# A change to a kernel

A Trainium2 kernel in Tile. Each change is traced through the code before it is run; then its result is given, and at the end why.

## The inputs

From the reference program:

~~~python
D_MODEL = 1024
BATCH = 1
SEQ = 512
DEPTH = 1
PLE_DIM = 256
MOBA_HEADS = 8
MOBA_HEAD_DIM = D_MODEL // 16
MOBA_WIDTH = MOBA_HEADS * MOBA_HEAD_DIM
MOBA_BLOCK = 256
MOBA_TOPK = 3
MOBA_Q_CHUNK = 64
RET_HEADS = 4
RET_HEAD_DIM = D_MODEL // 8
RET_WIDTH = RET_HEADS * RET_HEAD_DIM
RET_CHUNK = 256
MIX_WIDTH = MOBA_WIDTH + RET_WIDTH
IN_PROJ_WIDTH = 3 * MOBA_WIDTH + 4 * RET_WIDTH
SEQ_PAD_MULTIPLE = 256
D_FF = 2816
CONV_WIDTH = 3
RMS_EPS = 1e-6
GN_EPS = 1e-5
kernel_name = "hymba_moba_retnet_convffn_ple"
_drawn_inputs = setup_inputs
def setup_inputs(seed: int = 0) -> dict:
    key = jax.random.key(seed)
    ks = jax.random.split(key, 17)
    f32 = jnp.float32
    def nrm(k, shape, scale):
        return jax.random.normal(k, shape, f32) * scale
    def gain(k, shape):
        return 1.0 + 0.02 * jax.random.normal(k, shape, f32)
    return {
        "x": nrm(ks[0], (BATCH, SEQ, D_MODEL), 1.0),
        "p": nrm(ks[1], (DEPTH, BATCH, SEQ, PLE_DIM), 1.0),
        "attn_norm": gain(ks[2], (DEPTH, D_MODEL)),
        "w_in": nrm(ks[3], (DEPTH, D_MODEL, IN_PROJ_WIDTH), D_MODEL ** -0.5),
        "ret_norm": gain(ks[4], (DEPTH, RET_WIDTH)),
        "w_out": nrm(ks[5], (DEPTH, MIX_WIDTH, D_MODEL), MIX_WIDTH ** -0.5),
        "ffn_norm": gain(ks[6], (DEPTH, D_MODEL)),
        "w_up": nrm(ks[7], (DEPTH, D_MODEL, D_FF), D_MODEL ** -0.5),
        "w_gate": nrm(ks[8], (DEPTH, D_MODEL, D_FF), D_MODEL ** -0.5),
        "conv_w": nrm(ks[9], (DEPTH, CONV_WIDTH, D_FF), CONV_WIDTH ** -0.5),
        "conv_b": nrm(ks[10], (DEPTH, D_FF), 0.01),
        "w_down": nrm(ks[11], (DEPTH, D_FF, D_MODEL), D_FF ** -0.5),
        "ple_norm": gain(ks[12], (DEPTH, D_MODEL)),
        "w_ple": nrm(ks[13], (DEPTH, PLE_DIM, D_MODEL), PLE_DIM ** -0.5),
        "w_ple_gate": nrm(ks[14], (DEPTH, D_MODEL, D_MODEL), D_MODEL ** -0.5),
        "final_norm": gain(ks[15], (D_MODEL,)),
    }
def setup_inputs(seed=0):
    import zlib
    import numpy as np
    out = dict(_drawn_inputs(seed))
    spreads = {}
    factors = {'attn_norm': 3.098,
     'ret_norm': 7.192,
     'ffn_norm': 10.718,
     'conv_b': 31.787,
     'ple_norm': 200.0,
     'final_norm': 23.374,
     'p': 6.569,
     'w_ple': 6.536,
     'w_ple_gate': 8.0}
    for name, (base, spread) in spreads.items():
        noise = np.random.default_rng([zlib.crc32(name.encode()), seed]).standard_normal(out[name].shape)
        drawn = base * np.exp(spread * noise) if base else spread * noise
        out[name] = __import__('jax').numpy.asarray(drawn.astype(out[name].dtype))
    for name, factor in factors.items():
        out[name] = (out[name] * factor).astype(out[name].dtype)
    return out
~~~

## The kernel

This version passes the check below. Parts that the changes do not touch are left out, as marked.

~~~python
from contextlib import ExitStack
import numpy as np
import concourse.bass as bass
import concourse.tile as tile
from concourse import mybir
from concourse.masks import make_identity
from concourse._compat import with_exitstack
F32 = mybir.dt.float32
F32R = mybir.dt.float32r
I32 = mybir.dt.int32
AF = mybir.ActivationFunctionType
ALU = mybir.AluOpType
AX = mybir.AxisListType
P = 128
T = 512
D = 1024
NT = T // P
ND = D // P
HM = 8
DH = 64
MW = HM * DH
HR = 4
DR = 128
RW = HR * DR
F = 2816
NF = F // P
PLE = 256
# ... lines 28 to 34 stand in the diff
                        conv_w, conv_b, w_down, ple_norm, w_ple, w_ple_gate, final_norm, decay, out):
    nc = tc.nc
    x, p, w_in, w_out, w_up, w_gate, w_down, w_ple, w_ple_gate = (
        x[0], p[0, 0], w_in[0], w_out[0], w_up[0], w_gate[0], w_down[0], w_ple[0], w_ple_gate[0])
    out = out[0]
    const = ctx.enter_context(tc.tile_pool(name="const", bufs=1))
# ... lines 41 to 46 stand in the diff
        n_of[s] = n_of.get(s, 0) + 1
# ... lines 48 to 66 stand in the diff
        hi = hi_of(src, s, scale=g)
        lo = h2k(s + "l", F32R)
        nc.vector.scalar_tensor_tensor(lo, src, g, f(hi), op0=ALU.mult, op1=ALU.subtract)
        return hi, lo
    def mm3(acc, a, b, first, last):
        nc.tensor.matmul(acc, a[0], b[0], start=first, stop=False)
        nc.tensor.matmul(acc, a[0], b[1], start=False, stop=False)
        nc.tensor.matmul(acc, a[1], b[0], start=False, stop=last)
    jobs, parts, ready, pindex = [], [], {}, {}
    def add_job(load, shape, keys, heaped=False):
# ... lines 77 to 83 stand in the diff
                runs = [(0, len(c0s))]
            else:
                runs = [(j, 1) for j in range(len(c0s))]
            for j, n in runs:
                nc.sync.dma_start(raw[:, :, j * per:(j + n) * per],
                                  src[k0 * P:(k0 + nk) * P, c0s[j]:c0s[j] + n * per].rearrange("(k p) c -> p k c", p=P))
        add_job(load, (nk, len(c0s) * per, per), keys)
    def w_rows(keys, src, k0, c0, heaped=False):
        def load(raw):
# ... lines 93 to 102 stand in the diff
            issued[0] += 1
    def last_of(engine):
# ... lines 105 to 116 stand in the diff
                hi, lo = (wpool.tile([P, 1024], F32R, tag=tag, name=nm(tag), bufs=3)[:, :n * c].rearrange(
                    "p (k c) -> p k c", k=n) for tag in ("wh", "wl"))
                nc.scalar.activation(hi, part, AF.Copy)
                aside = key[0] in ("mv", "rq", "rk", "rg", "mq", "mk", "out") and key not in (("mv", 0), ("mv", 1))
                (nc.gpsimd if aside else nc.vector).tensor_tensor(lo, part, f(hi), op=ALU.subtract)
                ready[key] = (hi, lo)
            halved[0] += 1
    def need(key, ahead=1):
        prepare(pindex[key] + 1 + ahead)
        return ready.pop(key)
    QK = {"mq": 0, "mk": MW, "mv": 2 * MW, "rq": 3 * MW, "rk": 3 * MW + RW, "rv": 3 * MW + 2 * RW,
          "rg": 3 * MW + 3 * RW}
    for k in range(2):
        w_rows([("mv", 2 * k), ("mv", 2 * k + 1)], w_in, 4 * k, QK["mv"])
    feature_tiles = [(n, h) for h in range(HR) for n in ("rq", "rk", "rg")]
    feature_tiles += [(n, h) for h in range(HR) for n in ("mq", "mk")]
    for i in range(0, len(feature_tiles), 2):
        two = feature_tiles[i:i + 2]
        w_cols(two, w_in, 0, ND, [QK[n] + P * h for n, h in two])
        if i >= 16:
            w_cols([("out", 1, i // 2 - 8)], w_out, 4, 4, [256 * (i // 2 - 8)], 256)
    w_cols([("out", 1, 2), ("out", 1, 3)], w_out, 4, 4, [512, 768], 256)
    for g in range(2):
        w_cols([("out", 0, 2 * g), ("out", 0, 2 * g + 1)], w_out, 0, 4, [512 * g, 512 * g + 256], 256)
# ... lines 141 to 148 stand in the diff
                    w_rows([("pg", 0, 4 * (g - 2) + j) for j in range(4)], w_ple_gate, 4 * (g - 2), 0, True)
                w_cols([("down", h, kc, 2 * g), ("down", h, kc, 2 * g + 1)], w_down, f0 + kc * nf // 2, nf // 2,
                       [256 * g, 256 * g + P])
    for k in range(2):
        w_rows([("pg", 1, 4 * k + j) for j in range(4)], w_ple_gate, 4 * k, T, True)
    ident = const.tile([P, P], F32, name="ident")
    make_identity(nc, ident)
    xn, vraw = [], []
    grow = const.tile([ND, P], F32, name="grow")
    nc.gpsimd.dma_start(grow, attn_norm[0].rearrange("(r c) -> r c", c=P))
    for k in range(ND):
        t = h2k("xn")
        nc.sync.dma_start(t.rearrange("p (t c) -> p t c", t=NT),
                          x[:, k * P:(k + 1) * P].rearrange("(t p) c -> p t c", p=P))
        xn.append(t)
        t = h2k("vraw")
        nc.sync.dma_start(t, w_in[k * P:(k + 1) * P, QK["rv"]:QK["rv"] + RW])
        vraw.append(t)
    ones = const.tile([P, 1], F32, name="ones")
    nc.vector.memset(ones, 1.0)
    blank = h2k("blank", F32R)
    nc.vector.memset(f(blank), 0.0)
    warm = ps("warm")
    for i in range(6):
        nc.tensor.matmul(warm, blank[:, :P], blank, start=True, stop=True)
    nc.scalar.activation(blank[:, :P], f(blank[:, :P]), AF.Copy)
    vrow = const.tile([V_ROWS, P], F32, name="vrow")
    for r, a in ((V_FFN, ffn_norm), (V_PLE, ple_norm), (V_RET, ret_norm)):
        v = a[0].rearrange("(r c) -> r c", c=P)
        nc.sync.dma_start(vrow[r:r + v.shape[0], :], v)
    nc.sync.dma_start(vrow[V_CW:V_CB, :], conv_w[0].rearrange("j (r c) -> (j r) c", c=P))
    nc.sync.dma_start(vrow[V_CB:V_ROWS, :], conv_b[0].rearrange("(r c) -> r c", c=P))
    fetch(2)
    gv_ps = ps("gv")
    nc.tensor.transpose(gv_ps[:, :ND], grow, ident[:ND, :ND])
    gv = const.tile([P, ND], F32, name="gv")
    nc.vector.tensor_copy(gv, gv_ps[:, :ND])
    def rsqrt(total, n, scale, eps, s):
        v = sm(s + "v", n)
        nc.vector.tensor_scalar(v, total, scale, eps, op0=ALU.mult, op1=ALU.add)
        return rsqrt_of(v, n, s)
    def rsqrt_of(v, n, s):
# ... lines 191 to 193 left out
        nc.vector.tensor_scalar(half, v, -0.5, None, op0=ALU.mult)
        y0 = sm(s + "y", n, I32)
        nc.vector.tensor_scalar(y0, sh, -1.0, float(0x5F3759DF), op0=ALU.mult, op1=ALU.add)
        y = y0.bitcast(F32)
        for i in range(3):
            t = sm(s + "t", n)
            if n == 1:
                nc.vector.scalar_tensor_tensor(t, y, half, y, op0=ALU.mult, op1=ALU.mult)
            else:
                nc.vector.tensor_tensor(t, y, y, op=ALU.mult)
                nc.vector.tensor_tensor(t, t, half, op=ALU.mult)
            y2 = sm(s + "y", n)
            nc.vector.scalar_tensor_tensor(y2, t, 1.5, y, op0=ALU.add, op1=ALU.mult)
            y = y2
        return y
    def row_of(y, s):
        r = ps(s)
        for t in range(NT):
            nc.tensor.transpose(r[:, t * P:(t + 1) * P], y[:, t:t + 1].to_broadcast([P, P]), ident)
        return r
    def column_sums(sq, s):
        r = ps(s)
        for t in range(NT):
            nc.tensor.matmul(r[:, t:t + 1], sq[:, t * P:(t + 1) * P], ones, start=True, stop=True)
        return r[:, :NT]
    xT, h1 = [], []
    ss = const.tile([P, ND, NT], F32, name="ss")
    def enter(k):
        tp = ps("xt")
        for t in range(NT):
# ... lines 224 to 234 stand in the diff
        return wh, wl
    def sum_squares(k):
        sq = h2k("sq")
        nc.gpsimd.tensor_tensor(sq, xn[k], xn[k], op=ALU.mult)
        nc.vector.tensor_reduce(ss[:, k, :], sq.rearrange("p (t c) -> p t c", t=NT), axis=AX.X, op=ALU.add)
    def token_tile(k, t):
        return h1[k][0][:, t * P:(t + 1) * P], h1[k][1][:, t * P:(t + 1) * P]
    rv_acc = [ps("rv") for _ in range(NT)]
    w_next = enter(0)
    for k in range(ND):
        w = w_next
        if k + 1 < ND:
            w_next = enter(k + 1)
        if k + 2 == ND:
            with tc.issue_after(last_of(mybir.EngineType.Activation)), tc.issue_after(last_of(mybir.EngineType.DVE)):
                prepare(2)
        for t in range(NT):
            mm3(rv_acc[t], token_tile(k, t), w, k == 0, k == ND - 1)
        sum_squares(k)
    tot = sm("tot")
    nc.vector.tensor_reduce(tot, ss.rearrange("p k t -> p t k"), axis=AX.X, op=ALU.add)
    r1 = const.tile([P, NT], F32, name="r1")
    nc.vector.tensor_copy(r1, rsqrt(tot, NT, 1.0 / D, RMS_EPS, "r1"))
    vec_ps = ps("vec")
    nc.tensor.transpose(vec_ps[:, :V_ROWS], vrow, ident[:V_ROWS, :V_ROWS])
    vec = const.tile([P, V_ROWS], F32, name="vec")
    nc.scalar.activation(vec, vec_ps[:, :V_ROWS], AF.Copy)
    def g_of(row):
        return vec[:, row:row + 1]
    base = h2k("base")
    nc.gpsimd.iota(base, pattern=[[1, T]], base=-384, channel_multiplier=-1, allow_small_or_imprecise_dtypes=True)
    nc.gpsimd.affine_select(base, base, pattern=[[-1, T]], base=384, channel_multiplier=1,
                            compare_op=ALU.is_ge, fill=NEG)
    mv_acc = []
    rv, mv = [], []
    for kk in range(4):
        w = need(("mv", kk))
        for t in range(NT):
            if kk == 0:
                mv_acc.append(ps("mv"))
            for k in (2 * kk, 2 * kk + 1):
                mm3(mv_acc[t], token_tile(k, t), (w[0][:, k % 2, :], w[1][:, k % 2, :]), k == 0, k == ND - 1)
        a = h2k("va")
        nc.scalar.activation(a, rv_acc[kk], AF.Copy, scale=r1[:, kk:kk + 1])
        mean = sm("vm")
        nc.vector.tensor_reduce(mean, a.rearrange("p (h e) -> p h e", h=HR), axis=AX.X, op=ALU.add)
        nc.vector.tensor_scalar(mean, mean, 1.0 / DR, None, op0=ALU.mult)
        c = h2k("vc")
# ... lines 283 to 289 stand in the diff
            nc.scalar.activation(r1b, r1p, AF.Copy)
    mix = [None] * ND
    HALF = (slice(0, DH), slice(DH, 2 * DH))
    qs, sil = {}, {}
    def project(name, i):
        w = need((name, i))
        acc = ps("pj")
        for k in range(ND):
            mm3(acc, (w[0][:, k, :], w[1][:, k, :]), h1[k], k == 0, k == ND - 1)
        t = h2k("pt")
        nc.vector.scalar_tensor_tensor(t, acc, DH ** -0.5 if name == "mq" else 1.0, r1b, op0=ALU.mult, op1=ALU.mult)
        if name == "rg":
            sil[i] = h2k("sil")
            nc.scalar.activation(sil[i], t, AF.Silu)
        elif name == "mq":
            two = [h2k("mq", F32R) for _ in range(2)]
            for e in range(2):
                nc.scalar.activation(two[e][HALF[e]], t[HALF[e]], AF.Copy)
                nc.vector.tensor_tensor(two[e][HALF[1 - e]], t[HALF[e]], f(two[e][HALF[e]]), op=ALU.subtract)
            qs[name, i] = two
        elif name == "mk":
            hi = hi_of(t, "mk")
            two = [h2k("mk", F32R) for _ in range(2)]
            for e in range(2):
                nc.sync.dma_start(f(two[e][HALF[1 - e]]), f(hi[HALF[e]]))
                nc.vector.tensor_tensor(two[e][HALF[e]], t[HALF[e]], f(hi[HALF[e]]), op=ALU.subtract)
            qs[name, i] = (hi, two)
        else:
# ... lines 318 to 324 stand in the diff
    def ret_decay(h):
        decs[h] = h2k("dec")
        nc.sync.dma_start(decs[h], decay[h])
    def ret_scores(h):
        q, k = qs.pop(("rq", h)), qs.pop(("rk", h))
        dec = decs.pop(h)
        if h + 1 < HR:
            ret_decay(h + 1)
        rs[h] = []
        for kt in range(NT):
            q0 = min(kt, 2) * P
            own = kt * P
            s = ps("rs")
            mm3(s[:, q0:], (k[0][:, own:own + P], k[1][:, own:own + P]), (q[0][:, q0:], q[1][:, q0:]), True, True)
            t = h2k("rt")
            nc.vector.tensor_tensor(t[:, own:], s[:, own:], dec[:, :T - own], op=ALU.mult)
            hi, lo = corner[2] if kt == NT - 1 else (h2k("rh", F32R), h2k("rl", F32R))
            nc.scalar.activation(hi[:, own:], t[:, own:], AF.Copy)
            nc.vector.tensor_tensor(lo[:, own:], t[:, own:], f(hi[:, own:]), op=ALU.subtract)
            rs[h].append((hi, lo))
    def ret_values(h):
        o = ps("ro")
        vc = slice(h * DR, (h + 1) * DR)
        for kt, (hi, lo) in enumerate(rs.pop(h)):
            q0 = min(kt, 2) * P
            mm3(o[:, q0:], (rv[kt][0][:, vc], rv[kt][1][:, vc]), (hi[:, q0:], lo[:, q0:]), kt == 0, kt == NT - 1)
        sq = h2k("rsq")
        nc.scalar.activation(sq, o, AF.Square)
        t1 = h2k("rt1")
        nc.vector.scalar_tensor_tensor(t1, o, g_of(V_RET + h), sil[h], op0=ALU.mult, op1=ALU.mult)
        rt[h] = sq, t1
    def ret_sums(h):
        sq, t1 = rt[h]
        rt[h] = rsqrt(column_sums(sq, "rcs"), NT, 1.0 / DR, GN_EPS, "rr"), t1
    def ret_gate(h):
        y, t1 = rt.pop(h)
        t2 = h2k("rt2")
        nc.vector.tensor_tensor(t2, row_of(y, "rrow"), t1, op=ALU.mult)
        mix[MW // P + h] = split(t2, "mx")
    biases, probs, probsT = {}, {}, {}
    def moba_bias(h):
        biases[h] = h2k("bias")
        nc.gpsimd.tensor_scalar(biases[h], base, 2.0 ** -(h + 1), None, op0=ALU.mult)
    def softmax(s, h, qt, e):
        keys = P * (qt + 1)
        least = sm("ml", 1)
        nc.vector.tensor_tensor_reduce(e, s[:, :keys], biases[h][:, T - keys:], scale=-1.0,
                                       scalar=3.4e38, op0=ALU.add, op1=ALU.min, accum_out=least)
        total = sm("mt", 1)
        nc.scalar.activation(e, e, AF.Exp, bias=least, scale=-1.0, accum_out=total)
        inv = sm("mi", 1)
        nc.vector.reciprocal(inv, total)
        nc.vector.tensor_scalar(e, e, inv, None, op0=ALU.mult)
    def moba_scores(g, b):
        q, (kh, kx) = qs["mq", g], qs["mk", g]
        pr = probs[g, b] = {}
        if b == 0:
            both = [h2k("me") for _ in range(2)]
        for qt in (2 * b, 2 * b + 1):
            keys = P * (qt + 1)
            wide = max(keys, 256)
            ss = [ps("ms") for _ in range(2)]
            own = slice(qt * P, (qt + 1) * P)
            for e in range(2):
# ... lines 389 to 391 left out
            for e in range(2):
                if b == 0:
                    pr[e, qt] = both[e][:, qt * P:qt * P + keys]
                else:
                    pr[e, qt] = h2k("me")[:, :keys]
                softmax(ss[e], 2 * g + e, qt, pr[e, qt])
        if b == 1:
            del qs["mq", g], qs["mk", g]
            for e in range(2):
                del biases[2 * g + e]
        elif g + 1 < HM // 2:
            for e in range(2):
                moba_bias(2 * g + 2 + e)
    def moba_turn(g, b):
        pr = probs.pop((g, b))
        probsT[g, b] = []
        for e in range(2):
            for kp in range(b, -1, -1):
                tp = ps("mp")
                hi, lo = corner[e] if kp == b else (h2k("mph", F32R), h2k("mpl", F32R))
                c0 = P if kp == b else 0
                for kt, c in ((2 * kp + 1, 0), (2 * kp, 256)):
                    for i in range(2):
                        qt = 2 * b + i
                        if kt <= qt:
                            nc.tensor.transpose(tp[:, c + i * P:c + (i + 1) * P], pr[e, qt][:, kt * P:(kt + 1) * P],
                                                ident)
                nc.scalar.activation(hi[:, c0:], tp[:, c0:], AF.Copy)
                nc.vector.tensor_tensor(lo[:, c0:], tp[:, c0:], f(hi[:, c0:]), op=ALU.subtract)
                probsT[g, b].append((e, kp, hi, lo))
    def moba_values(g, b):
        o = ps("mo")
        for e, kp, hi, lo in probsT.pop((g, b)):
            acc = o[:, e * 256:(e + 1) * 256]
            for kt, c in ((2 * kp + 1, 0), (2 * kp, 256)):
                v = mv[kt][g // 2][:, (2 * (g % 2) + e) * P:(2 * (g % 2) + e + 1) * P]
                nc.tensor.matmul(acc, v, hi[:, c:c + 256], start=kt == 2 * b + 1, stop=False)
                nc.tensor.matmul(acc, v, lo[:, c:c + 256], start=False, stop=kt == 0)
        if b == 0:
            mix[g] = (h2k("mxh", F32R), h2k("mxl", F32R))
        hi, lo = (m[:, b * 256:(b + 1) * 256] for m in mix[g])
        rest, t = h2k("mr"), h2k("mt")
        for e in range(2):
            acc = o[:, e * 256:(e + 1) * 256]
            nc.scalar.activation(rest[HALF[e], :256], acc[HALF[1 - e]], AF.Copy)
            nc.vector.tensor_tensor(t[HALF[e], :256], acc[HALF[e]], rest[HALF[e], :256], op=ALU.add)
        nc.scalar.activation(hi, t[:, :256], AF.Copy)
        nc.vector.tensor_tensor(lo, t[:, :256], f(hi), op=ALU.subtract)
    wout = {}
    def out_half(half, dt):
        if dt % 2 == 0:
            wout[half] = need(("out", half, dt // 2))
        w = wout[half]
        c = slice((dt % 2) * P, (dt % 2 + 1) * P)
        acc = ps("ou")
        for k in range(4):
            mm3(acc, (w[0][:, k, c], w[1][:, k, c]), mix[4 * half + k], k == 0, k == 3)
        return acc
    def out_two(dt, ks, accs=None):
        if accs is None:
            wout[dt] = need(("out", 0, dt // 2))
        accs = accs or [ps("ou") for _ in range(2)]
        for i in range(2):
            c = slice(i * P, (i + 1) * P)
            for k in ks:
                mm3(accs[i], (wout[dt][0][:, k, c], wout[dt][1][:, k, c]), mix[k], k == 0, k == 3)
        return accs
    def out_first(dt):
        acc = out_half(1, dt)
        t = h2k("x1p")
        nc.vector.tensor_tensor(t, acc, xT[dt], op=ALU.add)
        xT[dt] = t
    pT, wp, pw = [], {}, {}
    ple_in = {}
    def ple_load():
        for c in range(2):
            for k in range(2):
                t = ple_in["w", c, k] = h2k("wpr")
                nc.sync.dma_start(t, w_ple[k * P:(k + 1) * P, c * T:(c + 1) * T])
        for j in range(2):
            t = ple_in["p", j] = h2k("pn")
            nc.sync.dma_start(t.rearrange("p (t c) -> p t c", t=2),
                              p[j * 256:(j + 1) * 256, :].rearrange("(t p) c -> p t c", p=P))
    def ple_turn(j):
        tp = ps("pt")
        for t in range(NT):
            c = (t % 2) * PLE + j * P
            nc.tensor.transpose(tp[:, t * P:(t + 1) * P], ple_in["p", t // 2][:, c:c + P], ident)
        pT.append(split(tp, "pT"))
    def ple_weights(c, k):
        w = ple_in.pop(("w", c, k))
        hi = hi_of(w, "wp")
        lo = h2k("wpl", F32R)
        nc.gpsimd.tensor_tensor(lo, w, f(hi), op=ALU.subtract)
        wp[c, k] = hi, lo
    def ple_product(t, c):
# ... lines 488 to 497 stand in the diff
            hi, lo = v[:, 0:4:3, :], v[:, 1:3, :]
            nc.scalar.activation(hi, acc, AF.Copy, scale=r1[:, t:t + 1])
            nc.vector.scalar_tensor_tensor(lo, acc, r1[:, t:t + 1], f(hi), op0=ALU.mult, op1=ALU.subtract)
    ret_decay(0)
    project("rq", 0)
    moba_v(0)
    project("rk", 0)
    moba_v(1)
    moba_v(2)
    project("rg", 0)
    tiles = feature_tiles[3:15]
    for h in range(HR):
        ret_scores(h)
        project(*tiles[3 * h])
        ret_values(h)
        if h == 0:
            moba_v(3)
        if h:
            ret_gate(h - 1)
        project(*tiles[3 * h + 1])
        ret_sums(h)
# ... lines 519 to 523 left out
    mid = [lambda dt=dt: out_first(dt) for dt in range(ND)]
    few = [lambda t=t, c=c: ple_product(t, c) for c in range(2) for t in range(NT)]
# ... lines 526 to 536 left out
        if i == 0:
            ret_gate(HR - 1)
        if i == HM + 1:
            out_accs[0] = out_two(0, range(3))
        if i >= 2:
            moba_values((i - 2) // 2, i % 2)
        if 1 <= i <= HM:
            moba_turn((i - 1) // 2, (i - 1) % 2)
        for go in fills[2 * i + 1]:
            go()
        if 1 <= i < 5:
            ple_weights((i - 1) // 2, (i - 1) % 2)
        if i in (2, 3):
            ple_turn(i - 2)
    out_accs[2] = out_two(2, range(3))
    for dt in range(0, 4, 2):
        out_two(dt, [3], out_accs[dt])
    def squares(t, sums):
        sq = h2k("sq")
        nc.scalar.activation(sq, t, AF.Square)
        if sums is None:
            return sq
# ... lines 559 to 565 stand in the diff
    for dt in range(ND):
        acc = out_accs[dt // 2 * 2][dt % 2] if dt < 4 else out_half(0, dt)
# ... lines 568 to 619 stand in the diff
                for i in range(2):
                    w = need(("down", h, kc, 2 * g + i))
                    for k in range(nk):
                        mm3(accs[i], (w[0][:, k, :], w[1][:, k, :]), act[kc * nk + k], kc == 0 and k == 0,
                            kc == 1 and k == nk - 1)
# ... lines 625 to 642 stand in the diff
            w = wg[c, k]
            mm3(acc[:, lo:hi], (h3[k][0][:, t * P:(t + 1) * P], h3[k][1][:, t * P:(t + 1) * P]),
                (w[0][:, lo:hi], w[1][:, lo:hi]), k == 0, k == ND - 1)
        return acc
    def x2_back(t, c):
        tp = ps("x2t")
        for i in range(4):
            nc.tensor.transpose(tp[:, i * P:(i + 1) * P], x2[4 * c + i][:, t * P:(t + 1) * P], ident)
        return tp
    def finish(t, c, accs, xt, cuts):
        s, m, sq = h2k("sg"), h2k("sm"), h2k("fsq")
        y = x3[t, c] = h2k("x3")
        cols = [slice(*cut) for cut in cuts]
# ... lines 656 to 662 stand in the diff
                                           op1=ALU.add, accum_out=mean[t])
        if len(cuts) == 1:
            yn = x3[t, c] = h2k("x3n")
            nc.gpsimd.tensor_tensor(yn, y, fn[c], op=ALU.mult)
    for k in range(ND):
        wg[0, k] = need(("pg", 0, k), 0)
    for c in range(2):
        for t in range(NT):
            if c == 0:
                for k in (2 * t, 2 * t + 1):
                    wg[1, k] = need(("pg", 1, k), 0)
            cuts = [(0, 256), (256, T)] if (t, c) == (NT - 1, 1) else [(0, T)]
            if (t, c) == (0, 0):
                early = [gate_product(i, 0, 0, T, None, range(ND - 1)) for i in range(2)]
                for i in range(2):
                    gate_product(i, 0, 0, T, early[i], [ND - 1])
                r3 = rsqrt(column_sums(sums, "cs3"), NT, 1.0 / D, RMS_EPS, "r3")
            last = (t, c) == (NT - 1, 1)
            xt = x2_back(t, c) if last else None
            if c == 0 and t < 2:
                accs = [early[t]]
            else:
                accs = [gate_product(t, c, *cut) for cut in cuts]
            xt = xt or x2_back(t, c)
            finish(t, c, accs, xt, cuts)
            if c == 0:
                continue
            o = [h2k("o") for _ in range(2)]
            r4 = rsqrt_of(mean[t], 1, "r4")
            if not last:
                for i in range(2):
                    nc.gpsimd.tensor_scalar(o[i], x3[t, i], r4, None, op0=ALU.mult)
            else:
                nc.scalar.activation(o[0], x3[t, 0], AF.Copy, scale=r4)
                for q in range(2):
                    v = slice(q * 256, (q + 1) * 256)
                    nc.vector.scalar_tensor_tensor(o[1][:, v], x3[t, 1][:, v], r4, fn[1][:, v],
                                                   op0=ALU.mult, op1=ALU.mult)
                    nc.sync.dma_start(out[t * P:(t + 1) * P, T + v.start:T + v.stop], o[1][:, v])
                nc.scalar.dma_start(out[t * P:(t + 1) * P, :T], o[0])
# ... lines 703 to 708 stand in the diff
            continue
        if before is not None:
            tc.add_manual_dep(ins, before.name, mybir.DependencyInfo(
                mybir.DependencyClass.NoSync, mybir.DependencyReason.DATA), reason="program order")
        before = ins
def decay_table():
    h = np.arange(HR, dtype=np.float64)
    lg = np.log1p(-np.exp2(-5.0 - h))
    d = np.arange(T)[None, :] - np.arange(P)[:, None]
    t = np.where(d >= 0, np.exp(lg[:, None, None] * np.maximum(d, 0)), 0.0) * DR ** -0.5
    return np.ascontiguousarray(t.astype(np.float32))
_INS = ["x", "p", "attn_norm", "w_in", "ret_norm", "w_out", "ffn_norm", "w_up", "w_gate", "conv_w", "conv_b",
        "w_down", "ple_norm", "w_ple", "w_ple_gate", "final_norm"]
def kernel(**inputs):
    import concourse.bacc as _bacc
    from concourse.bass_utils import run_bass_kernel_spmd as _run
    nc = _bacc.Bacc("TRN2", target_bir_lowering=False, num_devices=1)
    arrays, args = {}, []
    for name in _INS:
        a = np.ascontiguousarray(inputs[name])
        arrays[f"in_{name}_dram"] = a
        args.append(nc.dram_tensor(f"in_{name}_dram", a.shape, mybir.dt.from_np(a.dtype), kind="ExternalInput").ap())
    dec = decay_table()
    arrays["decay_dram"] = dec
    args.append(nc.dram_tensor("decay_dram", dec.shape, F32, kind="ExternalInput").ap())
    args.append(nc.dram_tensor("out_0_dram", (1, T, D), F32, kind="ExternalOutput").ap())
# ... lines 735 to 738 left out
~~~

## The check

Each version is built for the chip and then run in the instruction-level simulator with its race detector on. The run must end, and the outputs must be finite and agree with the reference within bounds. A version can fail by a data race, a semaphore race, a deadlock, NaN or inf, wrong values, a read of memory that it has not written, or a refusal by the build. The simulator fills memory that was never written with NaN and refuses most reads of bytes that still belong to an earlier tile. Tile gives a tile its slot at its first write; tiles of one tag take their slots in the order in which the code first writes them, while other ready work may be reordered; a deadlock over slots is found when the kernel is built. The race detector takes semaphore waits and drains, with what follows from them, as order. Queue order serves between TensorE's matmuls and transposes, except in the row-tile case below; on another engine it does not order a compute instruction's write after an earlier compute instruction's read, whatever the distance. It also counts as data races, when nothing orders them, two engines on one PSUM bank and 32-partition quadrant, reads included; two matmuls from different row tiles of one tiling mode into one bank and quadrant; and two Pool instructions in which different Q7 cores both read or both write the same 16 partitions, the cores being counted from each operand's start partition. A wait on an engine's compute instruction covers its earlier compute instructions. Most reads of SBUF or PSUM bytes last written under another tensor's name are refused, padding included.

## Change 1, to the kernel above

~~~diff
--- before.py
+++ after.py
@@ -28,7 +28,9 @@
 RMS_EPS = 1e-6
 GN_EPS = 1e-5
 NEG = -3.0e38
-HEAP = 80
+HEAP = 40
+PHASE = 38
+RAW = 3
 V_FFN, V_PLE, V_RET, V_CW, V_CB, V_ROWS = 0, 8, 16, 20, 86, 108
 @with_exitstack
 def hybrid_layer_kernel(ctx, tc, x, p, attn_norm, w_in, ret_norm, w_out, ffn_norm, w_up, w_gate,
@@ -41,6 +43,9 @@
     heap = ctx.enter_context(tc.tile_pool(name="heap", bufs=HEAP))
     wpool = ctx.enter_context(tc.tile_pool(name="wpool", bufs=1))
     small = ctx.enter_context(tc.tile_pool(name="small", bufs=4))
+    kept = ctx.enter_context(tc.tile_pool(name="kept", bufs=1, space=bass.MemoryType.DRAM))
+    open_pool = [tc.tile_pool(name="early", bufs=PHASE)]
+    phase = [open_pool[0].__enter__()]
     psum = ctx.enter_context(tc.tile_pool(name="psum", bufs=8, space=bass.MemoryType.PSUM))
     n_of = {}
     def nm(s):
@@ -48,19 +53,21 @@
         return f"{s}_{n_of[s]}"
     def h2k(s, dt=F32):
         return heap.tile([P, T], dt, tag="b2k", name=nm(s))
+    def p2k(s, dt=F32R):
+        return phase[0].tile([P, T], dt, tag="p2k", name=nm(s), bufs=PHASE)
     def ps(s):
         return psum.tile([P, T], F32, tag="ps", name=nm(s))
     def sm(s, n=4, dt=F32):
         return small.tile([P, n], dt, tag=f"sm{n}", name=nm(s), bufs=12)
     def f(a):
         return a.bitcast(F32)
-    def hi_of(src, s, scale=None):
-        hi = h2k(s + "h", F32R)
+    def hi_of(src, s, scale=None, of=h2k):
+        hi = of(s + "h", F32R)
         nc.scalar.activation(hi, src, AF.Copy, scale=1.0 if scale is None else scale)
         return hi
-    def split(src, s):
-        hi = hi_of(src, s)
-        lo = h2k(s + "l", F32R)
+    def split(src, s, of=h2k):
+        hi = hi_of(src, s, of=of)
+        lo = of(s + "l", F32R)
         nc.vector.tensor_tensor(lo, src, f(hi), op=ALU.subtract)
         return hi, lo
     def split_scaled(src, g, s):
@@ -77,7 +84,17 @@
         jobs.append([load, shape, None])
         for i, key in enumerate(keys):
             pindex[key] = len(parts)
-            parts.append((key, len(jobs) - 1, i, heaped))
+            parts.append((key, len(jobs) - 1, i, heaped, len(jobs) - 1 if i + 1 == len(keys) else None))
+    def add_unit(u, ft):
+        for r in range(2):
+            def load(raw, c0=(ft + r) * P):
+                for m, src in enumerate((w_up, w_gate)):
+                    nc.sync.dma_start(raw[:, m * ND:(m + 1) * ND, :],
+                                      src[:, c0:c0 + P].rearrange("(k p) c -> p k c", p=P))
+            jobs.append([load, (2 * ND, P, 0), None])
+        for i in range(7):
+            pindex["unit", u, i] = len(parts)
+            parts.append((("unit", u, i), len(jobs) - 1, i, False, len(jobs) + i - 7 if i >= 5 else None))
     def w_cols(keys, src, k0, nk, c0s, per=P):
         def load(raw):
             if all(b - a == per for a, b in zip(c0s, c0s[1:])):
@@ -93,10 +110,31 @@
             nc.sync.dma_start(raw, src[k0 * P:(k0 + 4) * P, c0:c0 + T].rearrange("(k p) c -> p k c", p=P))
         add_job(load, (4, T, 0), keys, heaped)
     issued, halved = [0], [0]
+    late, sums_of = [None], {}
+    def combine(raw0, raw1, i):
+        a11, a12, a21, a22 = raw0[:, 0::2, :], raw0[:, 1::2, :], raw1[:, 0::2, :], raw1[:, 1::2, :]
+        def add(name, a, b, op):
+            t = sums_of[name] = late[0].tile([P, ND, P], F32, tag="ws", name=nm("ws"), bufs=2)
+            nc.gpsimd.tensor_tensor(t, a, b, op=op)
+            return t
+        if i == 2:
+            src = add("s1", a21, a22, ALU.add)
+        elif i == 3:
+            src = add("s2", sums_of.pop("s1"), a11, ALU.subtract)
+        elif i == 4:
+            src = add("s4", a12, sums_of.pop("s2"), ALU.subtract)
+        elif i == 5:
+            src = add("s3", a11, a21, ALU.subtract)
+        else:
+            src = (a11, a12, None, None, None, None, a22)[i]
+        hi, lo = (wpool.tile([P, ND, P], F32R, tag=tag, name=nm(tag), bufs=3) for tag in ("wh", "wl"))
+        nc.scalar.activation(hi, src, AF.Copy)
+        nc.vector.tensor_tensor(lo, src, f(hi), op=ALU.subtract)
+        return hi, lo
     def fetch(upto):
         while issued[0] < min(upto, len(jobs)):
             load, (nk, cols, _), _ = job = jobs[issued[0]]
-            raw = wpool.tile([P, 2048], F32, tag="wr", name=nm("wr"), bufs=2)[:, :nk * cols]
+            raw = wpool.tile([P, 2048], F32, tag="wr", name=nm("wr"), bufs=RAW)[:, :nk * cols]
             raw = raw.rearrange("p (k c) -> p k c", k=nk)
             load(raw)
             job[2] = raw
@@ -105,12 +143,13 @@
         return next(i for i in reversed(nc.cur_bb.bb.instructions) if i.engine == engine)
     def prepare(upto):
         while halved[0] < min(upto, len(parts)):
-            key, j, i, heaped = parts[halved[0]]
-            final = halved[0] + 1 == len(parts) or parts[halved[0] + 1][1] != j
-            fetch(j + 2 if final else j + 1)
+            key, j, i, heaped, done = parts[halved[0]]
+            fetch(done + RAW if done is not None else j + 1)
             (nk, cols, per), raw = jobs[j][1:]
-            if heaped:
-                ready[key] = split(raw[:, i, :], "wg")
+            if key[0] == "unit":
+                ready[key] = combine(jobs[j - 1][2], raw, i)
+            elif heaped:
+                ready[key] = split(raw[:, i, :], "wg", p2k)
             else:
                 part = raw[:, :, i * per:(i + 1) * per] if per else raw[:, 2 * i:2 * i + 2, :]
                 n, c = part.shape[1:]
@@ -141,8 +180,11 @@
     HALVES = ((0, 12), (12, 10))
     for h, (f0, nf) in enumerate(HALVES):
         for ft in range(f0, f0 + nf, 2):
-            w_cols([("up", ft), ("up", ft + 1)], w_up, 0, ND, [ft * P, (ft + 1) * P])
-            w_cols([("gate", ft), ("gate", ft + 1)], w_gate, 0, ND, [ft * P, (ft + 1) * P])
+            if ft == 0:
+                w_cols([("up", ft), ("up", ft + 1)], w_up, 0, ND, [ft * P, (ft + 1) * P])
+                w_cols([("gate", ft), ("gate", ft + 1)], w_gate, 0, ND, [ft * P, (ft + 1) * P])
+            else:
+                add_unit(ft // 2, ft)
         for g in range(4):
             for kc in range(2):
                 if h == 1 and g >= 2 and kc == 1:
@@ -224,11 +266,11 @@
             nc.tensor.transpose(tp[:, t * P:(t + 1) * P], xn[k][:, t * P:(t + 1) * P], ident)
         wh = hi_of(vraw[k], "rvw")
         g = gv[:, k:k + 1]
-        hi = hi_of(tp, "h1", scale=g)
+        hi = hi_of(tp, "h1", scale=g, of=p2k)
         r = h2k("xT")
         nc.scalar.activation(r, tp, AF.Copy)
         xT.append(r)
-        wl, lo = h2k("rvwl", F32R), h2k("h1l", F32R)
+        wl, lo = h2k("rvwl", F32R), p2k("h1l")
         nc.vector.tensor_tensor(wl, vraw[k], f(wh), op=ALU.subtract)
         nc.vector.scalar_tensor_tensor(lo, tp, g, f(hi), op0=ALU.mult, op1=ALU.subtract)
         h1.append((hi, lo))
@@ -283,7 +325,7 @@
         for h in range(HR):
             nc.vector.tensor_scalar(c[:, h * DR:(h + 1) * DR], a[:, h * DR:(h + 1) * DR], mean[:, h:h + 1], None,
                                     op0=ALU.subtract)
-        rv.append(split(c, "rv"))
+        rv.append(split(c, "rv", p2k))
         if kk == 2:
             r1p = row_of(r1, "r1p")
             r1b = h2k("r1b")
@@ -318,7 +360,7 @@
             qs[name, i] = split(t, name)
     corner = []
     for i in range(3):
-        corner.append([h2k("corner", F32R) for _ in range(2)])
+        corner.append([p2k("corner") for _ in range(2)])
         for t in corner[i]:
             nc.gpsimd.memset(f(t[:, 256:384] if i == 2 else t[:, :P]), 0.0)
     rs, rt, decs = {}, {}, {}
@@ -488,10 +530,12 @@
         acc = ps("pw")
         for k in range(2):
             mm3(acc, (pT[k][0][:, t * P:(t + 1) * P], pT[k][1][:, t * P:(t + 1) * P]), wp[c, k], k == 0, k == 1)
-        pw[t, c] = h2k("pw")
-        nc.scalar.activation(pw[t, c], acc, AF.Copy)
+        y = h2k("pw")
+        nc.scalar.activation(y, acc, AF.Copy)
+        pw[t, c] = kept.tile([P, T], F32, name=nm("pwk"))
+        nc.sync.dma_start(pw[t, c], y)
     def moba_v(t):
-        mv.append([h2k("mv", F32R) for _ in range(2)])
+        mv.append([p2k("mv") for _ in range(2)])
         for g in range(HM // 2):
             acc = mv_acc[t][:, g * P:(g + 1) * P].rearrange("p (e d) -> p e d", e=2)
             v = mv[t][g // 2][:, (g % 2) * 256:(g % 2 + 1) * 256].rearrange("p (s d) -> p s d", s=4)
@@ -559,7 +603,12 @@
         s2 = h2k("sqs")
         nc.gpsimd.tensor_tensor(s2, sums, sq, op=ALU.add)
         return s2
-    x1, h2, sums = [], [], None
+    def next_phase(name):
+        phase[0] = None
+        open_pool[0].__exit__(None, None, None)
+        open_pool[0] = tc.tile_pool(name=name, bufs=PHASE)
+        return open_pool[0].__enter__()
+    x1, x1d, h2, sums = [], [], [], None
     def next_norm(dt):
         h2.append(split_scaled(x1[dt], g_of(V_FFN + dt), "h2"))
         return squares(x1[dt], sums)
@@ -568,52 +617,114 @@
         t = h2k("x1")
         nc.vector.tensor_tensor(t, acc, xT[dt], op=ALU.add)
         x1.append(t)
+        x1d.append(kept.tile([P, T], F32, name=nm("x1k")))
+        nc.sync.dma_start(x1d[dt], t)
         if dt:
             sums = next_norm(dt - 1)
     sums = next_norm(ND - 1)
-    wup = {}
-    def up_gate(name, ft, ks=range(ND), acc=None):
-        if acc is None:
-            acc = ps(name)
-            wup[ft] = need((name, ft))
-        w = wup[ft]
+    late[0] = next_phase("late")
+    def up_gate(name, ft, ks, acc, w):
         for k in ks:
             mm3(acc, (w[0][:, k, :], w[1][:, k, :]), h2[k], k == 0, k == ND - 1)
-        return acc
-    def activate(ft, up, gate):
-        u = wpool.tile([P, T + 2], F32, tag="u", name=nm("u"), bufs=2)
-        nc.gpsimd.memset(u[:, 0:2], 0.0)
-        nc.vector.tensor_tensor(u[:, 2:], up, r2b, op=ALU.mult)
-        c = h2k("c")
-        nc.scalar.activation(c, u[:, 2:], AF.Identity, scale=g_of(V_CW + 2 * NF + ft), bias=g_of(V_CB + ft))
-        c1 = h2k("c1")
-        nc.vector.scalar_tensor_tensor(c1, u[:, 1:T + 1], g_of(V_CW + NF + ft), c, op0=ALU.mult, op1=ALU.add)
-        c2 = h2k("c2")
-        nc.vector.scalar_tensor_tensor(c2, u[:, 0:T], g_of(V_CW + ft), c1, op0=ALU.mult, op1=ALU.add)
-        ge = h2k("ge")
-        nc.scalar.activation(ge, c2, AF.Gelu_apprx_tanh)
-        ga = h2k("ga")
-        nc.vector.tensor_tensor(ga, gate, r2b, op=ALU.mult)
-        a = h2k("a")
-        nc.vector.tensor_tensor(a, ge, ga, op=ALU.mult)
-        return split(a, "ac")
-    first_ups = [up_gate("up", i, range(ND - 1)) for i in range(2)]
+    def fresh_ug():
+        t = late[0].tile([P, 2, T + 2], F32, tag="ug", name=nm("ug"), bufs=3)
+        nc.gpsimd.memset(t[:, 0, 0:2], 0.0)
+        return t
+    def activate(ft, ug):
+        t = h2k("c")
+        nc.scalar.activation(t, ug[:, 0, 2:], AF.Identity, scale=g_of(V_CW + 2 * NF + ft), bias=g_of(V_CB + ft))
+        nc.vector.scalar_tensor_tensor(t, ug[:, 0, 1:T + 1], g_of(V_CW + NF + ft), t, op0=ALU.mult, op1=ALU.add)
+        nc.vector.scalar_tensor_tensor(t, ug[:, 0, 0:T], g_of(V_CW + ft), t, op0=ALU.mult, op1=ALU.add)
+        nc.scalar.activation(t, t, AF.Gelu_apprx_tanh)
+        nc.vector.tensor_tensor(t, t, ug[:, 1, 2:], op=ALU.mult)
+        return split(t, "ac")
+    w_first = [need(("up", i)) for i in range(2)]
+    acc_first = [ps("up") for _ in range(2)]
     for i in range(2):
-        up_gate("up", i, [ND - 1], first_ups[i])
+        up_gate("up", i, range(ND - 1), acc_first[i], w_first[i])
+    for i in range(2):
+        up_gate("up", i, [ND - 1], acc_first[i], w_first[i])
     r2 = rsqrt(column_sums(sums, "cs2"), NT, 1.0 / D, RMS_EPS, "r2")
-    first_gate = up_gate("gate", 0)
+    gates = [ps("gate") for _ in range(2)]
+    up_gate("gate", 0, range(ND), gates[0], need(("gate", 0)))
     r2p = row_of(r2, "r2p")
     r2b = h2k("r2b")
     nc.scalar.activation(r2b, r2p, AF.Copy)
+    HT = T // 2
+    tt = []
+    for j in range(ND // 2):
+        b1, b2 = x1[2 * j], x1[2 * j + 1]
+        for k in (2 * j, 2 * j + 1):
+            nc.vector.scalar_tensor_tensor(x1[k], x1[k], g_of(V_FFN + k), r2b, op0=ALU.mult, op1=ALU.mult)
+        t13, t24 = h2k("t13"), h2k("t24")
+        nc.gpsimd.tensor_tensor(t13[:, :HT], b1[:, HT:], b1[:, :HT], op=ALU.subtract)
+        nc.gpsimd.tensor_tensor(t24[:, :HT], b2[:, HT:], t13[:, :HT], op=ALU.subtract)
+        nc.gpsimd.tensor_tensor(t24[:, HT:], t24[:, :HT], b2[:, :HT], op=ALU.subtract)
+        nc.gpsimd.tensor_tensor(t13[:, HT:], b2[:, HT:], b1[:, HT:], op=ALU.subtract)
+        t = late[0].tile([P, 7, 2, HT], F32R, tag="tt", name=nm("tt"), bufs=4)
+        for src, s0, n in ((b1[:, :HT], 0, 1), (b2, 1, 2), (t13, 3, 2), (t24, 5, 2)):
+            src = src.rearrange("p (s c) -> p s c", s=n)
+            hi, lo = t[:, s0:s0 + n, 0, :], t[:, s0:s0 + n, 1, :]
+            nc.scalar.activation(hi, src, AF.Copy)
+            nc.vector.tensor_tensor(lo, src, f(hi), op=ALU.subtract)
+        tt.append(t)
+    up_gate("gate", 1, range(ND), gates[1], need(("gate", 1)))
+    firsts = []
+    for i in range(2):
+        ug = fresh_ug()
+        for m, acc in enumerate((acc_first[i], gates[i])):
+            nc.vector.tensor_tensor(ug[:, m, 2:], acc, r2b, op=ALU.mult)
+        firsts.append(activate(i, ug))
+    def two(t):
+        return t.rearrange("p (m c) -> p m c", m=2)
+    def product(u, i, slot, acc, first):
+        w = need(("unit", u, i), 2)
+        for m in range(2):
+            a = acc[:, m * HT:(m + 1) * HT]
+            for j in range(ND // 2):
+                wh, wl = w[0][:, 4 * m + j, :], w[1][:, 4 * m + j, :]
+                th, tl = tt[j][:, slot, 0, :], tt[j][:, slot, 1, :]
+                nc.tensor.matmul(a, wh, th, start=first and j == 0, stop=False)
+                nc.tensor.matmul(a, wh, tl, start=False, stop=False)
+                nc.tensor.matmul(a, wl, th, start=False, stop=j == ND // 2 - 1)
+    def snap(acc, s):
+        t = h2k(s)
+        nc.scalar.activation(t, acc, AF.Copy)
+        return two(t)
+    def unit(u):
+        ug = [fresh_ug() for _ in range(2)]
+        lo_half, hi_half = (slice(2, 2 + HT), slice(2 + HT, 2 + T))
+        x, y, z, v = ps("px"), ps("py"), ps("pz"), ps("pv")
+        product(u, 0, 0, x, True)
+        p1 = snap(x, "p1")
+        product(u, 1, 1, y, True)
+        nc.vector.tensor_tensor(ug[0][:, :, lo_half], two(y), p1, op=ALU.add)
+        product(u, 2, 3, z, True)
+        p5 = snap(z, "p5")
+        product(u, 3, 5, x, False)
+        u2 = snap(x, "u2")
+        product(u, 4, 2, z, False)
+        nc.vector.tensor_tensor(ug[0][:, :, hi_half], two(z), u2, op=ALU.add)
+        a0 = activate(2 * u, ug[0])
+        product(u, 5, 4, x, False)
+        u3 = snap(x, "u3")
+        nc.vector.tensor_tensor(ug[1][:, :, hi_half], two(x), p5, op=ALU.add)
+        product(u, 6, 6, v, True)
+        nc.vector.tensor_tensor(ug[1][:, :, lo_half], u3, two(v), op=ALU.subtract)
+        return [a0, activate(2 * u + 1, ug[1])]
     sums = None
-    h3, x2 = [], x1
+    h3, x2 = [], [None] * ND
     for h, (f0, nf) in enumerate(HALVES):
-        act = []
-        for ft in range(f0, f0 + nf, 2):
-            ups = first_ups if ft == 0 else [up_gate("up", ft + i) for i in range(2)]
-            for i in range(2):
-                act.append(activate(ft + i, ups[i], up_gate("gate", ft + i) if ft + i else first_gate))
+        act = firsts if h == 0 else []
+        for u in range(max(f0 // 2, 1), (f0 + nf) // 2):
+            act += unit(u)
+        if h == 1:
+            phase[0] = next_phase("last")
         nk = nf // 2
+        if h == 0:
+            for dt in range(ND):
+                x2[dt] = h2k("x1r")
+                nc.sync.dma_start(x2[dt], x1d[dt])
         for g in range(4):
             accs = [ps("dn") for _ in range(2)]
             for kc in range(2):
@@ -625,18 +736,22 @@
             for i in range(2):
                 dt = 2 * g + i
                 t = h2k("x2")
-                nc.vector.tensor_tensor(t, accs[i], x1[dt], op=ALU.add)
-                x1[dt] = t
+                nc.vector.tensor_tensor(t, accs[i], x2[dt], op=ALU.add)
+                x2[dt] = t
             if h == 1:
                 for i in range(2):
-                    t = x1[2 * g + i]
+                    t = x2[2 * g + i]
                     h3.append(split_scaled(t, g_of(V_PLE + 2 * g + i), "h3"))
                     sums = squares(t, sums)
-    fn = [h2k("fn") for _ in range(2)]
+    fn = [p2k("fn", F32) for _ in range(2)]
     with tc.issue_after(last_of(mybir.EngineType.SP)):
         for c in range(2):
             nc.sync.dma_start(fn[c], final_norm[None, c * T:(c + 1) * T].to_broadcast([P, T]))
-    wg, x3, mean = {}, {}, {}
+    wg, x3, mean, pws = {}, {}, {}, {}
+    for c in range(2):
+        for t in range(NT):
+            pws[t, c] = h2k("pwr")
+            nc.sync.dma_start(pws[t, c], pw[t, c])
     def gate_product(t, c, lo, hi, acc=None, ks=range(ND)):
         acc = ps("pg") if acc is None else acc
         for k in ks:
@@ -656,7 +771,7 @@
         for acc, v in zip(accs, cols):
             nc.scalar.activation(s[:, v], acc[:, v], AF.Sigmoid, scale=r3[:, t:t + 1])
         for v in cols:
-            nc.vector.tensor_tensor(m[:, v], s[:, v], pw[t, c][:, v], op=ALU.mult)
+            nc.vector.tensor_tensor(m[:, v], s[:, v], pws[t, c][:, v], op=ALU.mult)
             nc.vector.tensor_tensor(y[:, v], m[:, v], xt[:, v], op=ALU.add)
             before, mean[t] = mean.get(t, RMS_EPS), sm("fm", 1)
             nc.vector.tensor_tensor_reduce(sq[:, v], y[:, v], y[:, v], scale=1.0 / D, scalar=before, op0=ALU.mult,
@@ -703,6 +818,7 @@
                 break
             for i in range(2):
                 nc.sync.dma_start(out[t * P:(t + 1) * P, i * T:(i + 1) * T], o[i])
+    open_pool[0].__exit__(None, None, None)
     before = None
     for ins in list(nc.cur_bb.bb.instructions):
         if ins.engine != mybir.EngineType.PE:
~~~

### Trace

1. The hunks in order.
- Constants: `HEAP` 80 to 40, new `PHASE = 38`, `RAW = 3`.
- Pools: DRAM pool `kept`; a phase pool `early`, later reopened as `late` and `last`.
- `p2k` helper, tag `p2k`, 38 slots of 2 KiB; `hi_of` and `split` take an allocator `of`.
- `parts` gains a field `done`; `add_unit` adds two raw jobs and seven parts per pair of feature tiles.
- `combine` forms the seven weight operands, tag `ws` (2 slots) in `late`, halves in `wh`/`wl`.
- `wr` goes from 2 to 3 slots; `prepare` fetches up to `done + RAW`.
- up/gate jobs for `ft > 0` become units.
- h1 halves, rv, corner and mv move to `p2k`.
- `pw` and `x1` are parked in DRAM and reloaded as `pwr` and `x1r`.
- FFN rewritten: `ug` (3 slots), `tt` (4 slots), `product`, `snap`, `unit`, PSUM tiles px, py, pz, pv.
- `x2` becomes its own list; `fn` and the `wg` halves go to `p2k` in `last`; the pool is closed at the end.

2. SBUF per partition. Before: heap 160 KiB, `wr` 16, `wh`/`wl` 24, `u` about 4. After: heap 80, phase 76, `wr` 24, `wh`/`wl` 24, total 204 against 204, with `u` gone. `late` holds `tt` 4 × 14336, `ug` 3 × 4112 (padded 4128) and `ws` 2 × 4096: 57344 + 12384 + 8192 = 77920 bytes against 77824 for `early`. In bytes with `late`: 81920 + 77920 + 24576 + 24576 = 208992. The old total was 163840 + 16384 + 24576 + 2 × 2080 = 208960. The growth is some tens of bytes, and const and small are unchanged. The Trainium skill, page "SBUF — State Buffer", gives about 208 KiB (212992 bytes) usable, so about 4000 bytes remain for the small pools. This probably fits, provided the closed pool's space is reused.

3. `p2k` count in `early`: h1 16, rv 8, corner 6, mv 8, total 38, equal to `PHASE`. In `last`: `fn` 2 and `wg` 16 × 2 = 32, total 34. No slot shortage here.

4. Is the algebra right? With A11 = even k-blocks of tile `ft`, A12 odd, A21 and A22 from `ft + 1`, B11 = `b1[:, :HT]`, B12 = `b1[:, HT:]`, B21, B22 from `b2`. Slots of `tt`: 0 = B11, 1 = B21, 2 = B22, 3 = T1 = B12 − B11, 4 = T3 = B22 − B12, 5 = T2 = B22 − T1, 6 = T4 = T2 − B21. Parts: 0 = A11, 1 = A12, 2 = S1, 3 = S2, 4 = S4, 5 = S3, 6 = A22. Products: P1 = A11·B11, P2 = A12·B21, P5 = S1·T1, P6 = S2·T2, P3 = S4·B22, P7 = S3·T3, P4 = A22·T4. The outputs are P1 + P2, (P5 + P3) + (P1 + P6), (P1 + P6 + P7) + P5 and U3 − P4. These are Winograd's four blocks. `raw[:, 0::2, :]` over 16 blocks gives up at indices 0 to 3 and gate at 4 to 7, matching `4 * m + j`. On paper the scheme is correct, but only if x and z accumulate.

5. Does x accumulate? `x` is one `ps` tile of 512 fp32, one bank. In `product`, `a = acc[:, m * HT:(m + 1) * HT]`, so both halves m = 0 and m = 1 lie in that bank on all 128 partitions. The first matmul is `start=first and j == 0`, inside `for m in range(2)`.
- `product(u, 0, 0, x, True)`, m = 0: start at j = 0 clears the bank's bits, columns 0 to 255 are written and their bits set.
- m = 1: start at j = 0 again. The Trainium skill, page "PSUM — Partial Sum Buffer", states that a first matmul clears the written-bits over the whole 2 KiB bank in the quadrants it writes, leaving the data. Columns 0 to 255 keep P1 with bits clear; columns 256 to 511 end with bits set.
- `p1 = snap(x, "p1")` reads correct data in both halves.
- `product(u, 3, 5, x, False)`, m = 0, j = 0: `start=False` onto clear bits overwrites. Columns 0 to 255 now hold P6 alone, not P1 + P6. The m = 1 half adds correctly.
- z behaves alike: `product(u, 2, 3, z, True)` followed by `product(u, 4, 2, z, False)` leaves P3 in the up half, not P5 + P3.

6. Consequence. The up half of `ug[0]` hi_half is P3 + P6, lacking P1 and P5; `ug[1]` hi_half lacks P1, and `ug[1]` lo_half lacks P1 too. This holds for u = 1 to 5 and u = 6 to 10, so 20 of 22 feature tiles. The missing terms are half of a contraction, as large as the result itself. Values stay finite. The simulator follows the written-bits. `moba_values` is not the same case: there each column group e finishes before the next start and is never resumed. A builder check on groups sharing a bank could refuse this earlier; the Trainium skill says the chip raises no error, and it does not say what the builder does.

7. Raw slots: can fetch deadlock on `wr`? For a unit with jobs J−1 and J, part 5 has `done` = J−1 and is the last reader of raw0; part 6 has `done` = J. Preparing part 5 calls `fetch(J + 2)`, issuing J+1, so J−1, J and J+1 are live: three slots. Part 6 issues J+2 into the slot of J−1, whose last reader `s3` is already emitted. Part 0 of the next unit calls `fetch(j + 1)` with j = J+2, nothing new. Three slots suffice.

8. `wh`/`wl` with `need(..., 2)`: the part in use plus two ahead is three, equal to `bufs=3`. `w_first` holds up0 and up1 while gate0 is prepared: three again. `ws`: s1 feeds s2, s2 feeds s4, s4 takes the slot of s1 after s2 is made, s3 that of s2 after s4. Two slots hold. The first `combine` comes at `need(("gate", 1))`, after `late[0]` is set.

9. `late` against `last`: `next_phase("last")` runs after unit 10. Its `need(("unit", 10, 6), 2)` looks ahead over two down parts, not heaped. The heaped pg parts come from g = 2 of h = 1 on, when `phase[0]` is set. For h = 0 the look-ahead from the last down part prepares unit 6 part 0, with `late` still open. Names are valid at each use.

10. Heap of 40 slots. At the start xn and vraw hold 16, then xT adds 8. At h = 0: `act` holds 24, `x1r` 8, r2b and h2 are dead after the firsts, and `x2` tiles replace `x1r` as they go. Before `tt`: x1 8, h2 16, r2b, t13, t24, under 40. At h = 1: x2 8 plus act 20, then h3 grows to 16 while act stays live to g = 3: at g = 3 it is 8 + 20 + 12 = 40 with `sums` on top, 41 or more.

11. Checking step 10: at g = 2 the adds hold act 20, x2 8, and afterwards h3 reaches 12 and `sums` 1, giving 41, with temporaries `sq` beyond. All act tiles are still read at g = 3, whose matmuls need no heap slot, only PSUM `dn` and `wh`/`wl` halves. Those halves for g = 3, all but the first part's, are emitted after the g = 2 splits, but the scheduler may reorder ready work of another tag, and the pg halves use `p2k`. The g = 3 matmuls can then run and release act, kc = 0 first. So a shortage delays and need not deadlock; the attention peak lies partly in omitted lines and cannot be counted.

12. The in-place scaling of `x1[k]` follows the DMA `x1d` read and the h2 and `squares` reads of the same tile; these are tracked tile accesses, so the write waits. `ug[:, 1, 0:2]` is never written and never read, since only `ug[:, 1, 2:]` is used. Pool operands start at partition 0 and lie in SBUF.

13. Weighing. A slot deadlock on the smaller heap, or a refusal for space, would come at build time and first, but neither is shown by the printed lines. The overwrite in step 5 is certain on every schedule, since matmuls run in program order. The forecast is finite but wrong output from the lost P1 and P5 terms in the up projection.

Verdict before the run: it gives wrong values (chance of passing: 4 in 100).

### Result

The version deadlocked.

~~~text
DeadlockException: Deadlock detected!
Tile ms_16_2001 (needed by I-2003, InstMatmult from kernel.py::431) is waiting for a slot of tag 'ps' of pool 'psum' (bufs=8); all of that tag's slots are held by mo_1_1901, mp_4_1926, mp_6_1941, ms_13_1978, ms_14_1979, ms_15_2000, ou_2_1950, pt_19_1969.
Tile wh_27_2104 (needed by I-2106, InstActivation from kernel.py::158) is waiting for a slot of tag 'wh' of pool 'wpool' (bufs=3); all of that tag's slots are held by wh_24_1797, wh_25_2024, wh_26_2100.
Tile mk_5_1895 (needed by I-1898, InstTensorTensor from kernel.py::357) is waiting for a slot of tag 'b2k' of pool 'heap' (bufs=40); all of that tag's slots are held by base_1_427, bias_3_1641, bias_4_1643, bias_5_1862, bias_6_1864, me_7_1820, me_8_1821, mk_3_1678, mk_4_1679, mkh_2_1676, mkh_3_1893, mq_3_1577, mq_4_1578, mq_5_1773, mq_6_1774, mxh_1_1066, mxh_2_1268, mxh_3_1473, mxh_4_1691, mxl_1_1068, mxl_2_1270, mxl_3_1475, mxl_4_1693, pn_1_1595, pn_2_1597, pt_18_1891, r1b_1_566, wph_1_1816, wpl_1_1818, wpr_2_1589, wpr_3_1591, wpr_4_1593, x1p_1_1814, xT_2_169, xT_3_199, xT_4_229, xT_5_259, xT [cut]
Tile wr_18_2745 (needed by I-2746, InstDMACopy from kernel.py::105) is waiting for a slot of tag 'wr' of pool 'wpool' (bufs=3); all of that tag's slots are held by wr_15_2022, wr_16_2098, wr_17_2329.
If the tiles on a line above must be live at the same time, raise bufs= for their tag or give some of them another tag.
  line 851, in kernel: with tile.TileContext(nc, schedule_with_timeline_sim=True) as tc:
~~~

## Trying a fix

The message names `mk_5` waiting on `b2k`, all 40 slots held; its list is cut. `HEAP = 40` gives the heap no share of released `p2k` slots. Before `project("mk", 2)`, program order holds `base`, `r1b`, eight xT/x1p, eight ret halves, four biases, four mq, three mk, six me, and seven PLE tiles: 42. Four mk tiles follow; the PSUM, `wh` and `wr` waits are consequences. Space is fixed, so idle `early` slots must serve. The eight rv slots fall free before mk 0: six mk tiles and the first mixing pair fit. PLE weights and turns can wait until the first product, likely after the last projection frees h1, and use `p2k`. Separately, step 5's overwrite needs one start per bank: `m == 0` only.

~~~diff
--- before.py
+++ after.py
@@ -351,6 +351,6 @@
             qs[name, i] = two
         elif name == "mk":
-            hi = hi_of(t, "mk")
-            two = [h2k("mk", F32R) for _ in range(2)]
+            hi = hi_of(t, "mk", of=p2k)
+            two = [p2k("mk") for _ in range(2)]
             for e in range(2):
                 nc.sync.dma_start(f(two[e][HALF[1 - e]]), f(hi[HALF[e]]))
@@ -471,5 +471,5 @@
                 nc.tensor.matmul(acc, v, lo[:, c:c + 256], start=False, stop=kt == 0)
         if b == 0:
-            mix[g] = (h2k("mxh", F32R), h2k("mxl", F32R))
+            mix[g] = (p2k("mxh"), p2k("mxl"))
         hi, lo = (m[:, b * 256:(b + 1) * 256] for m in mix[g])
         rest, t = h2k("mr"), h2k("mt")
@@ -507,8 +507,4 @@
     ple_in = {}
     def ple_load():
-        for c in range(2):
-            for k in range(2):
-                t = ple_in["w", c, k] = h2k("wpr")
-                nc.sync.dma_start(t, w_ple[k * P:(k + 1) * P, c * T:(c + 1) * T])
         for j in range(2):
             t = ple_in["p", j] = h2k("pn")
@@ -520,12 +516,19 @@
             c = (t % 2) * PLE + j * P
             nc.tensor.transpose(tp[:, t * P:(t + 1) * P], ple_in["p", t // 2][:, c:c + P], ident)
-        pT.append(split(tp, "pT"))
+        pT.append(split(tp, "pT", p2k))
     def ple_weights(c, k):
-        w = ple_in.pop(("w", c, k))
-        hi = hi_of(w, "wp")
-        lo = h2k("wpl", F32R)
+        w = h2k("wpr")
+        nc.sync.dma_start(w, w_ple[k * P:(k + 1) * P, c * T:(c + 1) * T])
+        hi = hi_of(w, "wp", of=p2k)
+        lo = p2k("wpl")
         nc.gpsimd.tensor_tensor(lo, w, f(hi), op=ALU.subtract)
         wp[c, k] = hi, lo
     def ple_product(t, c):
+        if not pT:
+            for j in range(2):
+                ple_turn(j)
+        if (c, 0) not in wp:
+            for k in range(2):
+                ple_weights(c, k)
         acc = ps("pw")
         for k in range(2):
@@ -589,8 +592,4 @@
         for go in fills[2 * i + 1]:
             go()
-        if 1 <= i < 5:
-            ple_weights((i - 1) // 2, (i - 1) % 2)
-        if i in (2, 3):
-            ple_turn(i - 2)
     out_accs[2] = out_two(2, range(3))
     for dt in range(0, 4, 2):
@@ -685,5 +684,5 @@
                 wh, wl = w[0][:, 4 * m + j, :], w[1][:, 4 * m + j, :]
                 th, tl = tt[j][:, slot, 0, :], tt[j][:, slot, 1, :]
-                nc.tensor.matmul(a, wh, th, start=first and j == 0, stop=False)
+                nc.tensor.matmul(a, wh, th, start=first and m == 0 and j == 0, stop=False)
                 nc.tensor.matmul(a, wh, tl, start=False, stop=False)
                 nc.tensor.matmul(a, wl, th, start=False, stop=j == ND // 2 - 1)
~~~

The heap peak in attention falls to about 38 of 40, at the four me tiles of `moba_scores(1, 1)`. `p2k` reaches exactly 38 while h1 lives, then about 36 with the twelve PLE halves. With one start per bank, x and z accumulate in both halves. Risks: a left-out fill calling a PLE product before the last projection would block `p2k`; the second down half exceeds 40 in program order, though its matmuls can run ahead. SBUF space remains tight. Chance of passing: 64 in 100.

The patched version stopped with an error in the simulator.

~~~text
RuntimeError: I-3275: start=False matmul into px_1_3249 outside an open accumulation group in that PSUM bank (none started, already stopped, or the data belongs to another group): missing start=True?
~~~

### A second try, on top of the first

The deadlock is gone; the version builds and runs. The first patch fell short on its second fault: the lost terms of step 5 were to be kept by one start per bank, and the simulator refuses that. In `product`, m = 0 ends with `stop=j == ND // 2 - 1`, so px_1's group is closed when m = 1 begins with `start=False`, which fits I-3275. Every `product(..., False)` resumes a stopped bank likewise, so restoring the old start alone would leave the x and z calls at fault. A repair can give each half of each product its own group and carry P1 and P5 outside PSUM. Holding groups open across `snap` would rest on reads inside an open group; separate groups per half already run in `moba_values`.

~~~diff
--- before.py
+++ after.py
@@ -677,5 +677,5 @@
     def two(t):
         return t.rearrange("p (m c) -> p m c", m=2)
-    def product(u, i, slot, acc, first):
+    def product(u, i, slot, acc):
         w = need(("unit", u, i), 2)
         for m in range(2):
@@ -684,5 +684,5 @@
                 wh, wl = w[0][:, 4 * m + j, :], w[1][:, 4 * m + j, :]
                 th, tl = tt[j][:, slot, 0, :], tt[j][:, slot, 1, :]
-                nc.tensor.matmul(a, wh, th, start=first and m == 0 and j == 0, stop=False)
+                nc.tensor.matmul(a, wh, th, start=j == 0, stop=False)
                 nc.tensor.matmul(a, wh, tl, start=False, stop=False)
                 nc.tensor.matmul(a, wl, th, start=False, stop=j == ND // 2 - 1)
@@ -695,19 +695,21 @@
         lo_half, hi_half = (slice(2, 2 + HT), slice(2 + HT, 2 + T))
         x, y, z, v = ps("px"), ps("py"), ps("pz"), ps("pv")
-        product(u, 0, 0, x, True)
+        product(u, 0, 0, x)
         p1 = snap(x, "p1")
-        product(u, 1, 1, y, True)
+        product(u, 1, 1, y)
         nc.vector.tensor_tensor(ug[0][:, :, lo_half], two(y), p1, op=ALU.add)
-        product(u, 2, 3, z, True)
+        product(u, 2, 3, z)
         p5 = snap(z, "p5")
-        product(u, 3, 5, x, False)
-        u2 = snap(x, "u2")
-        product(u, 4, 2, z, False)
-        nc.vector.tensor_tensor(ug[0][:, :, hi_half], two(z), u2, op=ALU.add)
+        product(u, 3, 5, x)
+        u2, u5, u3 = (two(h2k(s)) for s in ("u2", "u5", "u3"))
+        nc.vector.tensor_tensor(u2, two(x), p1, op=ALU.add)
+        nc.vector.tensor_tensor(u5, u2, p5, op=ALU.add)
+        product(u, 4, 2, z)
+        nc.vector.tensor_tensor(ug[0][:, :, hi_half], two(z), u5, op=ALU.add)
         a0 = activate(2 * u, ug[0])
-        product(u, 5, 4, x, False)
-        u3 = snap(x, "u3")
-        nc.vector.tensor_tensor(ug[1][:, :, hi_half], two(x), p5, op=ALU.add)
-        product(u, 6, 6, v, True)
+        product(u, 5, 4, x)
+        nc.vector.tensor_tensor(u3, two(x), u2, op=ALU.add)
+        nc.vector.tensor_tensor(ug[1][:, :, hi_half], two(x), u5, op=ALU.add)
+        product(u, 6, 6, v)
         nc.vector.tensor_tensor(ug[1][:, :, lo_half], u3, two(v), op=ALU.subtract)
         return [a0, activate(2 * u + 1, ug[1])]
~~~

Each half of each product now starts and stops its own group, and a later start clears only bits, so both halves stay readable. U2 = P1 + P6, U2 + P5 and U2 + P7 are formed in SBUF, with one PSUM input per instruction, so all four blocks are complete. Heap use in a unit stays near the former count. What remains is a fault later in the run, or the rounding of the extra sums, neither of which looks likely. Chance of passing: 80 in 100.

The patched version passed the check.

The run confirms the heap and PSUM repairs together, not hunk by hunk; the patched version was not run on a chip. The patch cures both faults. It gives up accumulating P1 with P6 and P7, and P5 with P3, in PSUM, and the spread of the PLE work over turns 1 to 4. The live counts and "likely after the last projection" guess at left-out fills. The first try's run did not test "x and z accumulate in both halves", because the simulator refused the matmul first. On trn2 the stop flag leaves the written-bits as they are, so the single start would have kept those sums there.

## Why change 1 failed

Tiles of one tag get slots in the order of their first writes, a rule that the check states, so one waiting `b2k` tile holds back every later one. Before the change, slots freed by h1 and rv returned to the same heap of 80.

The simulator adds a second rule for this kernel's matmuls: a `start=False` one needs an open group in its bank. The old `up_gate` stopped each accumulation only at `k == ND - 1`.

On a chip. The build stops while the instructions are being ordered, so no program exists and nothing reaches a chip.

The trace in hindsight. Step 11 closed with "the attention peak lies partly in omitted lines and cannot be counted", and step 10 jumped from the load phase to the FFN. No step counted the heap in the MoBA loop.

The printed allocators give most of that count. xT/`x1p` 8, `split(t2, "mx")` 8, `base` and `r1b` make 18 long-lived tiles. `ple_load` adds 6, and `moba_bias` for two head pairs adds 4, giving 28. One pair's mq 2, mk 3 and `me` 2 give 35. The next pair's projections add 2, 3 and `pt`, giving 41. The exact interleaving is left out, but this count called for ranking the deadlock first. Step 13's "neither is shown by the printed lines" was too weak a ground to rank it second, and its forecast was false.

Step 11's argument about the down projection fits the last run: the patched version leaves those lines as they were and passes. In the MoBA loop the shortage closes a circle: the held `mq_3`, `mq_4`, `mk_3`, `mk_4` and `mkh_2` are released only by `moba_scores(1, 1)`, whose `me` tiles come after the waiting `mk_5`.

The overwrite in step 5 was never seen as wrong values. The deadlock came first, and the refusal in the first try's run shows what would likely have come next: `product(u, 3, 5, x, False)` resumes a group that the P1 product had stopped. Step 5 looked at the starts and passed over `stop=j == ND // 2 - 1`. Its account of the written-bits holds, since the stop flag does not change them on trn2; the refusal is the simulator's own check.

To carry over. When a change cuts `bufs` of a tag shared by many tiles, count that tag's live tiles in every phase, including long-lived results and prefetched inputs. Where the count exceeds the slots, ask whether a held tile is released only by work that needs a later tile of that tag. If so, expect a deadlock when the kernel is built, before any numerical fault can show. When a product is to add onto an earlier one in PSUM, check the stop flags as well as the starts.
